# A change to a kernel

A Trainium2 kernel in raw Bass. Each change is traced through the code before it is run; then its result is given, and at the end why.

## The inputs

From the reference program:

~~~python
D_MODEL = 1024
BATCH = 1
SEQ = 256
DEPTH = 1
CHUNK = 64
N_META = 16
Q_BLOCK = 128
HEAD_DIM = 64
ROPE_DIM = HEAD_DIM // 4
ROPE_THETA = 500000.0
SB_HEADS = 8
DSA_HEADS = 8
KV_LATENT = 128
NOPE_DIM = HEAD_DIM - ROPE_DIM
IDX_HEADS = 8
IDX_DIM = 64
TOPK_MAX = 256
N_GROUPS = 4
EXP_PER_GROUP = 8
N_EXPERTS = N_GROUPS * EXP_PER_GROUP
TOP_E = 2
D_EXPERT = 512
EXPERT_BLOCK = 128
NORM_EPS = 1e-6
SB_W = SB_HEADS * HEAD_DIM
DSA_W = DSA_HEADS * HEAD_DIM
SPLITS = (SB_W, SB_W, SB_W, DSA_W, KV_LATENT, ROPE_DIM, IDX_HEADS * IDX_DIM, IDX_DIM, IDX_HEADS, D_MODEL, D_MODEL)
IN_WIDTH = 3 * SB_W + DSA_W + KV_LATENT + ROPE_DIM + IDX_HEADS * IDX_DIM + IDX_DIM + IDX_HEADS + 2 * D_MODEL
DEPTH_2 = 2
PAD = Q_BLOCK - N_META
N_A_LAYERS = DEPTH_2 // 2
N_B_LAYERS = DEPTH_2 - N_A_LAYERS
RMS_EPS = 1e-6
GN_EPS = 1e-5
ROPE_THETA_2 = 10000.0
MASK_VALUE = -1e30
RET_HEADS = 4
RET_QK_DIM = D_MODEL // RET_HEADS
RET_V_DIM = 2 * D_MODEL // RET_HEADS
MLA_HEADS = 8
def setup_inputs(seed=0):
    out = dict(first_inputs(seed))
    for name, value in second_inputs(seed + 1).items():
        if name != "x":
            out[name + "_2"] = value
    return out
def setup_inputs(seed=0):
    import zlib
    import numpy as np
    out = dict(_drawn_inputs(seed))
    spreads = {}
    factors = {'norm_ffn_g': 2.832,
     'b_group': 8.0,
     'b_router': 6.598,
     'norm_mix_g_2': 4.588,
     'norm_ffn_g_2': 4.977,
     'ret_gn_g_2': 8.0,
     'mla_norm_kv_g_2': 8.0,
     'mla_kv_a_norm_g_2': 8.0,
     'mla_q_a_norm_g_2': 8.0,
     'final_g_2': 2.786}
    for name, (base, spread) in spreads.items():
        noise = np.random.default_rng([zlib.crc32(name.encode()), seed]).standard_normal(out[name].shape)
        drawn = base * np.exp(spread * noise) if base else spread * noise
        out[name] = __import__('jax').numpy.asarray(drawn.astype(out[name].dtype))
    for name, factor in factors.items():
        out[name] = (out[name] * factor).astype(out[name].dtype)
    return out
~~~

## The kernel

This version passes the check below. Parts that the changes do not touch are left out, as marked.

~~~python
from contextlib import ExitStack
import numpy as np
import concourse.bass as bass
from concourse import mybir
F32 = mybir.dt.float32
F32R = mybir.dt.float32r
I32 = mybir.dt.int32
ALU = mybir.AluOpType
ACT = mybir.ActivationFunctionType
AX = mybir.AxisListType
P = 128
D = 1024
META = 16
SEQ = 256
T = META + SEQ
CHUNK = 64
KB = D // P
HEADS = 8
HD = 64
TOPK = min(256, SEQ // 4)
LAT = 128
# ... lines 22 to 82 left out
UNIT0 = {}
# ... lines 84 to 87 left out
    UNIT0[_name] = len(FREED)
# ... lines 89 to 102 left out
def program(nc, a, out):
# ... lines 104 to 107 left out
    RAW = [place(f"raw{i}", [4096], base0 + 16384 * i) for i in range(3)]
    WH = [place(f"wh{i}", [4096], base0 + 49152 + 16384 * i, F32R) for i in range(2)]
    WL = [place(f"wl{i}", [4096], base0 + 81920 + 16384 * i, F32R) for i in range(2)]
# ... lines 111 to 117 left out
    H, ident, ones, rot, cosw, sinw, gains, rs = fixed.values()
# ... lines 119 to 132 left out
    B = 4 * T
    UH = region("UH", [KB, T], 0, F32R)
    UL = region("UL", [KB, T], 8 * B, F32R)
    QA = region("QA", [4, T], 17408)
# ... lines 137 to 147 left out
    SQ = region("SQ", [KB, T], 48768)
# ... lines 149 to 168 left out
    RL = [region(f"RL{i}", [T], 74880 + B * i) for i in range(4)]
# ... lines 170 to 206 left out
    UMA = region("UMA", [T], 64384)
# ... lines 208 to 261 left out
    NEG2 = region("NEG2", [sum(MLA_KEYS)], 74304)
    PR2 = [region("PR2_first", [144], 75968), region("PR2_second", [T], 76544)]
    PT2 = [region(f"PT2{i}", [5 * P], 77632 + 2560 * i) for i in range(2)]
    SMALL2 = region("SMALL2", [8], 83840)
    OUT = region("OUT", [KB, T], 26112)
    with ExitStack() as ctx:
        def sem(name):
            return ctx.enter_context(nc.semaphore(name))
        PS = ctx.enter_context(nc.psum_tensor("PS", [P, 8, 512], F32))
# ... lines 271 to 276 stand in the diff
        freed = {"act": sem("freed_act"), "dve": sem("freed_dve")}
        act_step, dve_step, pool_step = sem("act_step"), sem("dve_step"), sem("pool_step")
        const_in, norm_in, h_in, h_in2, sb_in, bnd_in, dsa_in, moe_in, tab2_in, meta2_in, mla_in = (
            sem(x) for x in ("const_in", "norm_in", "h_in", "h_in2", "sb_in", "bnd_in", "dsa_in", "moe_in", "tab2_in", "meta2_in", "mla_in"))
        dec_in = [sem(f"dec_in{i}") for i in range(3)]
        sq_done, ssq_done, var_done, std_done, nrm_done, nhi_done, nlo_done = (
            sem(x) for x in ("sq_done", "ssq_done", "var_done", "std_done", "nrm_done", "nhi_done", "nlo_done"))
        rot_mm, rot_free, rot_done = sem("rot_mm"), sem("rot_free"), sem("rot_done")
        tt_mm, tt_done = sem("tt_mm"), sem("tt_done")
        gb_sig, sb_neg, sb_z, sb_l, sb_sp, sb_x, sb_e, sb_y, sb_yh, sb_yd = (
            sem(x) for x in ("gb_sig", "sb_neg", "sb_z", "sb_l", "sb_sp", "sb_x", "sb_e", "sb_y", "sb_yh", "sb_yd"))
        ix_mm, ix_relu, ix_used, ix_neg = sem("ix_mm"), sem("ix_relu"), sem("ix_used"), sem("ix_neg")
        kv_mm, kv_done, yb_mm, yb_done = sem("kv_mm"), sem("kv_done"), sem("yb_mm"), sem("yb_done")
        at_l, at_m, at_b, at_e, at_p, at_t, at_ca = (
            sem(x) for x in ("at_l", "at_m", "at_b", "at_e", "at_p", "at_t", "at_ca"))
        z_done, z_hi, z_lo = sem("z_done"), sem("z_hi"), sem("z_lo")
        rt_exp, rt_gd, rt_m = sem("rt_exp"), sem("rt_gd"), sem("rt_m")
        perm_done, tbl_done, ka_zero, diag_done = (
            sem(x) for x in ("perm_done", "tbl_done", "ka_zero", "diag_done"))
        xp_full = [sem(f"xp_full{i}") for i in range(9)]
        xd_done, xw_done, xh_done, xs_done, xt_done, xhid_done, xtr_done, xht_done, xy_done, xye_done, gt_done, xc_done = (
            sem(x) for x in ("xd_done", "xw_done", "xh_done", "xs_done", "xt_done", "xhid_done", "xtr_done",
                             "xht_done", "xy_done", "xye_done", "gt_done", "xc_done"))
        moe_hidden, moe_out, perm_half, dst_done, gt_half, slot_done = (
            sem(x) for x in ("moe_hidden", "moe_out", "perm_half", "dst_done", "gt_half", "slot_done"))
        rank_done, rank_free, rows_done, rows_read, xd_half, xw_half = (
            sem(x) for x in ("rank_done", "rank_free", "rows_done", "rows_read", "xd_half", "xw_half"))
        sq_first = sem("sq_first")
        xt_done = sem("tail_done")
        gsig_done = sem("gsig_done")
        rqk_done, rke_done, meta_hi, ms_step = (
            sem(x) for x in ("rqk_done", "rke_done", "meta_hi", "ms_step"))
        st_mm, st_done, vc_done, gr_done, rsum_done, rsq_done, gv_mm, gvar, gstd, rn_done, rhi_done, rlo_done = (
            sem(x) for x in ("st_mm", "st_done", "vc_done", "gr_done", "rsum_done", "rsq_done", "gv_mm",
                             "gvar", "gstd", "rn_done", "rhi_done", "rlo_done"))
        rlo_last = sem("rlo_last")
        hi_piece, lo_piece = sem("hi_piece"), sem("lo_piece")
        acc_done, rs_done, col_mm, col_done, msq_done, xm_done, g2_done, h_new, f_gate, gate_t, hg_done = (
            sem(x) for x in ("acc_done", "rs_done", "col_mm", "col_done", "msq_done", "xm_done", "g2_done",
                             "h_new", "f_gate", "gate_t", "hg_done"))
        out_done = [sem(f"out_done{i}") for i in range(2)]
        f_sig, f_hi, f_lo = (sem(x) for x in ("f_sig", "f_hi", "f_lo"))
        stored = sem("stored")
# ... lines 320 to 324 left out
        def sbank(s):
            return PS[:, 4 + s, :]
# ... lines 327 to 337 left out
        def _(sp):
            def load(dst, src, s):
                sp.dma_start(dst, src).then_inc(s, 16)
            def slab(n):
                if n >= 3:
                    sp.wait_ge(lo_done, n - 2)
                if FIRST_SLAB["ret_v"] <= n - 3 < FIRST_SLAB["ret_gate"]:
                    sp.wait_ge(unit_done, UNIT0["rv"] + 3 * (n - 3 - FIRST_SLAB["ret_v"]) + 1)
                name, blocks = SLABS[n]
# ... lines 347 to 367 stand in the diff
            load(WUV[:], a["w_uv"], dsa_in)
            load(WUK[:], a["w_uk"], dsa_in)
            sp.wait_ge(rot_done, 10)
            load(BND[:], a["bound"], bnd_in)
            sp.wait_ge(sb_yd, PAIRS)
            slab(11)
            sp.wait_ge(kv_mm, 7)
            sp.wait_ge(ix_neg, 2)
            slab(12)
            sp.wait_ge(yb_mm, 4)
            slab(13)
# ... lines 379 to 396 left out
            load(H[:, :, 0:META], a["meta2"], meta2_in)
            load(XPT[6][:], a["w13"][2, 0], xp_full[6])
            load(XPT[7][:], a["w13"][2, 1], xp_full[7])
            sp.wait_ge(ssq_done, 2)
# ... lines 401 to 421 left out
            for q in range(4):
                c = slice(1024 * q, 1024 * q + 1024)
                load(RAWX[:, c], a["ret_qk"][0][:, c], raw_first[q])
# ... lines 425 to 428 left out
            slab(N_FIRST + 1)
# ... lines 430 to 432 left out
            for n in range(N_FIRST + 2, FIRST_SLAB["ret_gate"] + 1):
                slab(n)
# ... lines 435 to 438 left out
            for n in range(FIRST_SLAB["ret_gate"] + 1, ahead):
                slab(n)
# ... lines 441 to 451 left out
            for half in range(2):
                k = slice(4 * half, 4 * half + 4)
                sp.wait_ge(out_done[half], 4)
# ... lines 455 to 457 left out
        def _(pe):
# ... lines 459 to 462 left out
            def product(g, n, at_, nk, xh, xl, ready={}, c0=0, bank=None):
                bank_free(g)
                bank = gbank(g) if bank is None else bank
                wh, wl = WH[n % 2], wl_of(n)
                for k in range(nk):
                    for sem_, count in ready.get(k, ()):
                        pe.wait_ge(sem_, count)
                    c = (at_ + k) * P
                    for j, (w, x) in enumerate(((wh, xh), (wh, xl), (wl, xh))):
                        mm = pe.matmul(bank[:, c0:T], w[:, c:c + P], x(k)[:, c0:],
                                       start=(k == 0 and j == 0), stop=(k == nk - 1 and j == 2))
                mm.then_inc(unit_done, 1)
            def slab_ready(n):
                pe.wait_ge(lo_done, n + 1)
            def token_major(g, n, nk, width, col, xh, xl, t0):
                bank_free(g)
                for k in range(nk):
                    c = k * width + col
                    for j, (x, w) in enumerate(((xh, WH[n % 2]), (xl, WH[n % 2]), (xh, wl_of(n)))):
# ... lines 482 to 484 left out
            def token_tail(g, n):
                bank_free(g)
                for k in range(KB):
                    j = k % 4
                    mm = pe.matmul(PS[32 * j:32 * j + 32, g % 4, 0:512], XT[:, k, :], raw(n)[:, 512 * k:512 * k + 512],
                                   start=(k < 4), stop=(k >= 4), skip_group_check=True)
                mm.then_inc(unit_done, 1)
            def keep_busy(bank, n):
                for _ in range(n):
                    pe.matmul(bank[:, 0:P], ones[:], ones[:], start=True, stop=True, skip_group_check=True)
            summed = [0]
            def turn(dst, src, m, n, first):
                if n < P:
                    return pe.matmul(dst, src, ident[0:m, 0:m], start=first, stop=True, skip_group_check=True)
                return pe.matmul(dst, src, ident[0:m, 0:m], start=first, stop=True, is_transpose=True,
                                 skip_group_check=True)
            def products_as_split(g, count, n, nk, xh, xl, parts, c0=0, before=lambda k: None):
                wh, wl = WH[n % 2], wl_of(n)
# ... lines 503 to 505 left out
                for k, u in order:
                    if k == 0:
                        bank_free(g + u)
                    if u == 0:
                        before(k)
                        if parts is not None:
                            pe.wait_ge(nhi_done, parts[0] + k + 1)
                            pe.wait_ge(nlo_done, parts[1] + k + 1)
# ... lines 514 to 519 left out
            def total(count, acc, bank, c0=0):
                pe.wait_ge(acc_done, count)
                pe.matmul(bank[:, c0:T], ones[:], acc[:, c0:], start=True, stop=True).then_inc(ssq_done, 1)
            def scale_columns(sem_, count):
                pe.wait_ge(sem_, count)
                for j, t0 in enumerate(TOK3):
                    mm = pe.matmul(sbank(3)[:, j:j + 1], rs[0:1, t0:t0 + P], ones[0:1, 0:1], start=(j == 0), stop=True,
                                   skip_group_check=True)
                for j in range(4):
                    mm = pe.matmul(PS[32 * j:32 * j + 32, 7, 3:4], rs[0:1, 240:272], ones[0:1, 0:1], start=False,
                                   stop=True, skip_group_check=True)
                mm.then_inc(col_mm, 1)
            U = (lambda k: UH[:, k, :]), (lambda k: UL[:, k, :])
            U1 = (lambda k: U1H[:, k, :]), (lambda k: U1L[:, k, :])
            U2 = (lambda k: U2H[:, k, :]), (lambda k: U2L[:, k, :])
# ... lines 535 to 557 stand in the diff
                token_major(UNIT0["va"] + j, 2, KB, 512, 0, *UT, t0)
            for n, name in ((3, "qb"), (4, "misc"), (5, "qi")):
                slab_ready(n)
                for u in range(4):
                    product(UNIT0[name] + u, n, 8 * u, KB, *U, c0=META if name[0] == "q" else 0)
            ROT = [(QB, j) for j in range(4)] + [(KR, None), (KI, None)] + [(QI, j) for j in range(4)]
            RAWS = [UNIT0["qb"] + j for j in range(4)] + [UNIT0["misc"] + 1, UNIT0["misc"] + 2] \
                + [UNIT0["qi"] + j for j in range(4)]
# ... lines 566 to 574 left out
            for n in range(6, 9):
                slab_ready(n)
                for u in range(4):
                    if 4 * (n - 6) + u == 11:
                        pe.wait_ge(rot_free, 7)
                        pe.wait_ge(in_scaled, 10)
                        for j, (q0, nk) in enumerate(QRY_TILES):
                            mm = pe.matmul(sbank(2)[:, 8 * j:8 * j + 8], WIT[0:8, q0:q0 + P], ident[0:8, 0:8],
                                           start=(j == 0), stop=True, skip_group_check=True)
                        mm.then_inc(tt_mm, 1)
                    product(UNIT0["ga"] + 4 * (n - 6) + u, n, 8 * u, KB, *U, c0=META)
                    if 4 * (n - 6) + u < 10:
                        rotate(4 * (n - 6) + u)
            def sb_scores(p):
# ... lines 589 to 591 left out
                for s in range(2):
                    pe.matmul(sbank(b + s)[:, 0:SBW], IDR[:], SBNEG[:], start=True, stop=False, skip_group_check=True)
                for j, (c, q, w) in enumerate(SB_COLS):
                    k0 = KEY_TILES[j][0]
                    for s in range(2):
                        r = slice(HD * s, HD * s + HD)
                        mm = pe.matmul(sbank(b + s)[:, c:c + w], KA[r, p, k0:k0 + P], QA[r, p, q:q + w],
                                       start=False, stop=True, skip_group_check=True)
                mm.then_inc(sb_z, 1)
            def sb_later(p):
                pe.wait_ge(sb_sp, p + 1)
                for s in range(2):
                    x, spl = sbank(2 * (p % 2) + s), SB_L[p % 2][:, s, :]
                    pe.matmul(x[:, 0:SBW], negu[:], spl, start=False, stop=False, skip_group_check=True)
                    for j, (c, q, w) in enumerate(SB_COLS):
                        for jj in range(j + 1, 3):
                            c2, q2, w2 = SB_COLS[jj]
                            mm = pe.matmul(x[:, c + q2 - q:c + q2 - q + w2], negones[:], spl[:, c2:c2 + w2],
                                           start=False, stop=True, skip_group_check=True)
                    mm.then_inc(sb_x, 1)
            def sb_values(p):
# ... lines 613 to 615 left out
                for j, (c, q, w) in enumerate(SB_COLS):
                    m = KEY_TILES[j][1]
                    for s in range(2):
                        r = slice(HD * s, HD * s + HD)
                        h = 2 * p + s
                        mm = pe.matmul(pair_bank(p)[r, q:q + w], VA[0:m, j, HD * h:HD * h + HD],
                                       SB_A[p % 2][0:m, s, c:c + w], start=(j == 0), stop=(j == 2),
                                       skip_group_check=True)
                mm.then_inc(sb_y, 1)
            def index_products(j0, n):
                for j in range(j0, j0 + n):
                    q0, nk = QRY_TILES[j // HEADS]
                    h = j % HEADS
                    r = slice(HD * (h % 2), HD * (h % 2) + HD)
# ... lines 630 to 760 left out
            def routed(k):
# ... lines 762 to 764 left out
                for t in range(NT):
                    mm = pe.matmul(sbank(1)[:, 36 * t:36 * t + 36], UM[:, k, META + P * t:META + P * t + P],
                                   small["WRT"][:, k, :], start=(k == 0 and t == 0), stop=(k == KB - 1),
                                   skip_group_check=True)
# ... lines 769 to 771 left out
                pe.wait_ge(sq_first, KB - 1 + KB - 2)
# ... lines 773 to 779 left out
                mm.then_inc(ssq_done, 1)
# ... lines 781 to 825 left out
            for t in range(NT):
                c = slice(NE * t, NE * t + NE)
                for tt in range(t):
                    pe.matmul(sbank(3)[:, c], ones[:], MM[:, tt, :], start=False, stop=False,
                              skip_group_check=True)
                mm = pe.matmul(sbank(3)[:, c], utri[:], MM[:, t, :], start=(t == 0), stop=True,
                               skip_group_check=True)
# ... lines 833 to 835 left out
            pe.matmul(sbank(1)[:, 0:NE], CB[0:NE, :], utri[0:NE, 0:NE], start=True, stop=True,
                      skip_group_check=True)
            pe.matmul(sbank(1)[0:NE, NE:NE + 1], utri[0:NE, 0:NE], CC[0:NE, 1:2], start=False, stop=False,
                      skip_group_check=True)
            pe.matmul(sbank(1)[0:NE, NE:NE + 1], ident[0:NE, 0:NE], CC[0:NE, 1:2], start=False, stop=True,
                      skip_group_check=True).then_inc(rank_done, 1)
# ... lines 842 to 870 left out
            def hidden(i, s, first=False):
                x, loads = buffers(i, s)
                pe.wait_ge(xht_done, i + (s + 1))
                for half in range(2):
                    if first and half == 1:
                        pe.wait_ge(xw_done, 2)
                    pe.wait_ge(xp_full[3 * x + half], loads)
                    for k in range(4):
                        for j in range(4):
                            mm = pe.matmul(PS[32 * j:32 * j + 32, 5 + s, 0:2 * P],
# ... lines 881 to 883 left out
                                           skip_group_check=True)
                mm.then_inc(xh_done, 1)
            def turned(i, s):
                pe.wait_ge(xhid_done, i + (s + 1))
                pe.matmul(PS[:, 5 + s, 2 * P:3 * P], HID[s][:], ident[:], start=True, stop=True,
                          skip_group_check=True).then_inc(xtr_done, 1)
# ... lines 890 to 950 left out
            def first_units(us, k):
                wh, wl = wh_of(N_FIRST), wl_of(N_FIRST)
                pe.wait_ge(nhi_done, 8 + k + 1)
                pe.wait_ge(nlo_done, 8 + k + 1)
# ... lines 955 to 961 left out
            def both_norms(k):
                pe.wait_ge(sq_done, 16 + k + 1)
                mm = pe.matmul(sbank(0)[:, META:T], G2[:, k, :], SQ3[:, k, META:], start=(k == 0), stop=(k == KB - 1))
                if k == KB - 1:
                    mm.then_inc(ssq_done, 1)
# ... lines 967 to 1105 left out
            pe.wait_ge(nlo_done, 8 * 5)
            pe.wait_ge(nhi_done, 8 * 5)
# ... lines 1108 to 1134 left out
            pe.wait_ge(nhi_done, 8 * 5 + 10)
# ... lines 1136 to 1186 left out
            def mla_weighted(h):
# ... lines 1188 to 1192 left out
                elif h == 4:
                    pe.wait_ge(freed["act"], FREED[UNIT0["vb2"]][1])
                o, pt, c = gbank(g), PT2[h % 2], slice(h * P, (h + 1) * P)
                pe.matmul(o[:, 0:2 * P], VM[:, 0, c], pt[:, 0:2 * P], start=True, stop=False, skip_group_check=True)
                pe.matmul(o[:, 0:P], VM[0:16, 1, c], pt[0:16, 2 * P:3 * P], start=False, stop=False,
                          skip_group_check=True)
                pe.matmul(o[:, P:2 * P], VM[0:112, 1, c], pt[0:112, 3 * P:4 * P], start=False, stop=False,
                          skip_group_check=True)
                pe.matmul(o[:, P:2 * P], VM[0:32, 2, c], pt[0:32, 4 * P:5 * P], start=False, stop=True,
                          skip_group_check=True).then_inc(unit_done, 1)
            def out_part(u, k0, k1):
# ... lines 1204 to 1207 left out
                for k in range(k0, k1):
                    pe.wait_ge(freed["dve"], FREED[UNIT0[f"om{k}"]][1])
                    c = (KB * u + k) * P
                    for j, (w, x) in enumerate(((WH[n % 2], OMH), (WH[n % 2], OML), (wl_of(n), OMH))):
# ... lines 1212 to 1217 left out
            for i, (h, t) in enumerate(MLA_STEPS):
# ... lines 1219 to 1226 left out
                elif i == 14:
                    out_part(1, 0, 6)
                elif i == 15:
# ... lines 1230 to 1237 left out
            for m in range(3, KB):
                if m == 4:
                    slab_ready(n + 1)
                product(UNIT0["mo"] + m, n + m // 4, 8 * (m % 4), KB,
# ... lines 1242 to 1244 left out
            pe.matmul(sbank(0)[:, META:T], ones[:], NACC[:, META:], start=True, stop=False)
            pe.wait_ge(sq_done, 16 + 50)
            pe.matmul(sbank(0)[:, META:T], ones[:], NSQ[:, 1, META:], start=False, stop=True).then_inc(ssq_done, 1)
        @block.scalar
        def _(act):
# ... lines 1250 to 1257 left out
            def hi(n):
                act.wait_ge(raw_full[n % 3], loads(n))
                if n >= 2:
                    act.wait_ge(unit_done, SLAB_UNITS[n - 2])
                w = SLABS[n][1] * P
                act.activation(WH[n % 2][:, 0:w], raw(n)[:, 0:w], ACT.Copy).then_inc(hi_done, 1)
            def read_out(g, dst, func=ACT.Copy, rows=slice(0, P), cols=slice(0, T), bank=None, **kw):
                act.wait_ge(unit_done, g + 1)
                bank = gbank(g) if bank is None else bank
                act.activation(dst, bank[rows, cols], func, **kw).then_inc(freed["act"], 1)
            norms = [0]
            def hi_part(n, q):
                if n == N_FIRST:
                    act.wait_ge(raw_first[q], 16 * 2)
                elif q == 0:
                    act.wait_ge(raw_full[n % 3], loads(n))
                    act.wait_ge(unit_done, SLAB_UNITS[n - 2])
                w = SLABS[n][1] * P // 4
                c = slice(w * q, w * q + w)
                act.activation(wh_of(n)[:, c], raw(n)[:, c], ACT.Copy)\
                    .then_inc(hi_piece if q < 3 else hi_done, 1)
            def squares(dst, src, nb=1):
                act.activation(dst, src, ACT.Square).then_inc(sq_done, nb)
            def square_of_sum(dst, name, m, c0=0):
                act.wait_ge(freed["dve"], FREED[UNIT0[name] + m][1])
                squares(dst[:, m, c0:], H[:, m, c0:])
            def root_mean(dst, sums, n, eps):
                c = GAINS[eps]
                return act.activation(dst, sums, ACT.Sqrt, scale=1.0 / n, bias=gains[:, c:c + 1])
            def std(n, t=rs, bank=0, eps="eps", c0=0):
                norms[0] += 1
                act.wait_ge(ssq_done, norms[0])
                root_mean(t[:, c0:], sbank(bank)[:, c0:T], n, eps).then_inc(std_done, 1)
            def scaled(dst, src, gain, k, c0=0):
                c = GAINS[gain] + k
                act.activation(dst, src, ACT.Copy, scale=gains[:, c:c + 1]).then_inc(nhi_done, 1)
            ring = [0]
            def ring_square(src, c0=0):
                j = ring[0]
                ring[0] += 1
                if j >= 2:
                    act.wait_ge(acc_done, 8 + j - 1)
                act.activation(NSQ[:, j % 2, c0:], src, ACT.Square).then_inc(sq_done, 1)
            def hi_of_first(n, q):
# ... lines 1302 to 1323 stand in the diff
            act.wait_ge(col_mm, 1)
            act.activation(RCOL[:], sbank(3)[:, 0:4], ACT.Copy).then_inc(col_done, 1)
            act.wait_ge(col_done, 1)
            for j in range(3):
                if j < 2:
                    read_out(UNIT0["va"] + j, VA[:, j, :], cols=slice(0, 512), scale=RCOL[:, j:j + 1])
                else:
                    read_out(UNIT0["va"] + j, VA[0:32, j, :], rows=slice(96, P), cols=slice(0, 512), scale=RCOL[96:P, j:j + 1])
            hi(4)
            for u in range(4):
                read_out(UNIT0["qb"] + u, QB[:, u, META:], cols=slice(META, T))
            hi(5)
            for u, dst in enumerate((CKV, KR, KI, WIT)):
                read_out(UNIT0["misc"] + u, dst[:])
            hi(6)
            for u in range(4):
                read_out(UNIT0["qi"] + u, QI[:, u, META:], cols=slice(META, T))
            hi(7)
            def gates(n, us=range(4)):
                for u in us:
                    k = 4 * (n - 6) + u
                    read_out(UNIT0["ga"] + k, (GA if k < KB else GB)[:, k % KB, META:], cols=slice(META, T))
# ... lines 1346 to 1349 left out
            act.activation(SBNEG[:], SBM[:], ACT.Copy).then_inc(sb_neg, 1)
            act.activation(IDR[:], ident[:], ACT.Copy).then_inc(sb_neg, 1)
            gates(6)
            hi(8)
            gates(7)
            sigmoids(GA, 0)
            hi(9)
            gates(8, range(3))
            act.wait_ge(tt_mm, 1)
            act.activation(WI[:], sbank(2)[:, 0:16].rearrange("p (t h) -> p t h", h=8), ACT.Copy).then_inc(tt_done, 1)
# ... lines 1360 to 1363 left out
            def sb_log(p):
# ... lines 1365 to 1367 left out
                link(act.activation(L[:], L[:], ACT.Exp, scale=-1.0))
                act.activation(L[:], L[:], ACT.Ln, bias=1.0).then_inc(sb_l, 1)
            def index_relu(j0, n):
                for j in range(j0, j0 + n):
# ... lines 1372 to 1375 left out
                    act.activation(RL[j % 4][:, 0:nk], index_bank(j)[:, 0:nk], ACT.Relu).then_inc(ix_relu, 1)
# ... lines 1377 to 1382 left out
            def sb_high(p):
                act.wait_ge(sb_y, p + 1)
                act.activation(YAH[:, p, META:], pair_bank(p)[:, META:T], ACT.Copy).then_inc(sb_yh, 1)
            def expanded_keys(p, count):
                act.wait_ge(kv_mm, count)
                act.activation(KH[:, p, :], sbank(p)[:, 0:T], ACT.Copy).then_inc(kv_done, 1)
            def expanded_values(j, count):
                m = DSA_KEYS[j][1]
                act.wait_ge(kv_mm, count)
                act.activation(VH[0:m, j, :], value_bank(j)[0:m, :], ACT.Copy).then_inc(kv_done, 1)
            def last_gate(u):
                read_out(UNIT0["gb"] + 4 + u, GB[:, 4 + u, META:], cols=slice(META, T), bank=last_gate_bank(u))
# ... lines 1395 to 1443 left out
            for i, (h, t) in enumerate(DSA_STEPS):
# ... lines 1445 to 1454 left out
                act.activation(pt[0:16, (3 + t) * P:(4 + t) * P], b[0:16, 2 * P:3 * P], ACT.Copy).then_inc(at_ca, 1)
# ... lines 1456 to 1462 left out
            for m in range(8):
                act.wait_ge(z_done, m + 1)
                act.activation(ZH[:, m, META:], ZT[:, m % 4, META:], ACT.Copy).then_inc(z_hi, 1)
# ... lines 1466 to 1471 left out
            act.wait_ge(ssq_done, norms[0])
            root_mean(small["RSC"][:], sbank(1)[:, 72:72 + NT], D, "eps").then_inc(std_done, 1)
            act.wait_ge(rt_gd, 1)
            for t in range(NT):
                for half in range(2):
                    c = slice(512 * half, 512 * half + 512)
                    read_out(UNIT0["utok"] + 2 * t + half, UTOK[:, t, c], cols=slice(0, 512),
                             scale=small["RSC"][:, t:t + 1])
# ... lines 1480 to 1495 left out
            act.activation(MSQ[:], H[:, :, 0:META], ACT.Square).then_inc(msq_done, 1)
# ... lines 1497 to 1499 left out
            def turned(i, s):
                act.wait_ge(xtr_done, i + (s + 1))
                act.activation(HT[s][:], PS[:, 5 + s, 2 * P:3 * P], ACT.Copy).then_inc(xht_done, 1)
            def outputs(i, s):
                act.wait_ge(xy_done, i + (s + 1))
                act.wait_ge(xc_done, i + (s + 1))
                act.activation(YS[s][:], PS[:, 7, 0:2 * P], ACT.Copy).then_inc(xye_done, 1)
# ... lines 1507 to 1526 left out
            act.activation(UH[:, :, 0:META], XM[:], ACT.Copy).then_inc(meta_hi, 1)
# ... lines 1528 to 1539 left out
            for m in range(KB):
                act.wait_ge(moe_out, m + 1)
                act.activation(UH[:, m, META:], H[:, m, META:], ACT.Copy, scale=GFG[:, m:m + 1]).then_inc(nhi_done, 1)
                act.activation(SQ3[:, m, META:], H[:, m, META:], ACT.Square).then_inc(sq_done, 1)
# ... lines 1544 to 1546 left out
            act.wait_ge(ssq_done, norms[0])
# ... lines 1548 to 1553 left out
            act.activation(RCOL[:], sbank(3)[:, 0:4], ACT.Copy).then_inc(col_done, 1)
# ... lines 1555 to 1588 left out
            for h in range(RH):
# ... lines 1590 to 1593 left out
                for v in range(4):
                    act.wait_ge(rn_done, 4 * h + v + 1)
                    act.activation(RHI[:, 4 * h + v, :], RSQ[h % 2][:, v, :], ACT.Copy).then_inc(rhi_done, 1)
# ... lines 1597 to 1605 left out
            def ffn(layer, c0=0):
# ... lines 1607 to 1610 left out
                def high_hidden(p):
                    act.wait_ge(freed["dve"], FREED[UNIT0[f"up{layer}"] + 2 * p + 1][1])
                    act.activation(hidden_tiles(layer, p)[0][:, c0:], FU[p % 2][:, c0:], ACT.Copy).then_inc(f_hi, 1)
# ... lines 1614 to 1655 left out
            act.activation(RCOL[:], sbank(3)[:, 0:4], ACT.Copy).then_inc(col_done, 1)
# ... lines 1657 to 1675 left out
            for i, (h, t) in enumerate(MLA_STEPS):
# ... lines 1677 to 1682 left out
                if t == 0:
                    act.activation(pt[:, 0:P], b[:, 0:P], ACT.Copy)
                    act.activation(pt[0:16, 2 * P:3 * P], b[0:16, P:2 * P], ACT.Copy).then_inc(at_ca, 1)
                else:
                    act.activation(pt[:, 0:4 * P].rearrange("p (j q) -> p j q", j=2)[:, :, P:2 * P],
                                   b[:, 0:2 * P].rearrange("p (j q) -> p j q", j=2), ACT.Copy)
                    act.activation(pt[0:32, 4 * P:5 * P], b[0:32, 2 * P:3 * P], ACT.Copy).then_inc(at_ca, 1)
                for name in MLA_FILL.get(i, ()):
                    if name[:2] == "vb":
                        values(UNIT0[name], int(name[2:]), slice(512, 1024))
                for name, q in MLA_PIECES.get(i, ()):
                    hi_part(FIRST_SLAB[name], q)
            for s in range(2):
                for u in range(4):
                    m = 4 * s + u
                    act.wait_ge(freed["dve"], FREED[UNIT0["mo"] + m][1])
                    ring_square(H[:, m, late], META)
                    scaled(U1H[:, m, late], H[:, m, late], "ffn1", m)
                    if u == 3 and s == 0:
                        hi(FIRST_SLAB["mla_o"] + 2)
            ffn(1, META)
            n = FIRST_SLAB["down1"]
            for s in range(8):
                if n + s + 2 < len(SLABS):
                    hi(n + s + 2)
                act.wait_ge(h_new, 8 + s + 1)
                ring_square(H[:, s, late], META)
                c = GAINS["final2"] + s
                act.activation(HG[:, s, late], H[:, s, late], ACT.Copy, scale=gains[:, c:c + 1]).then_inc(hg_done, 1)
                if s == 6:
                    act.activation(GFG[:, 0:1], ones[:, 0:1], ACT.Sqrt)
            std(D, c0=META)
        @block.vector
        def _(dve):
# ... lines 1717 to 1721 left out
            def lo(n):
                dve.wait_ge(hi_done, n + 1)
                w = SLABS[n][1] * P
                dve.tensor_tensor(wl_of(n)[:, 0:w], raw(n)[:, 0:w], WH[n % 2][:, 0:w].bitcast(F32),
                                  ALU.subtract).then_inc(lo_done, 1)
            pieces = [0]
            def lo_part(n, q):
# ... lines 1729 to 1734 left out
                c = slice(w * q, w * q + w)
                ins = dve.tensor_tensor(wl_of(n)[:, c], raw(n)[:, c], wh_of(n)[:, c].bitcast(F32), ALU.subtract)
# ... lines 1737 to 1745 left out
            def add_to_h(g, m, c0=0):
                dve.wait_ge(unit_done, g + 1)
                freeing(dve.tensor_tensor(H[:, m, c0:], gbank(g)[:, c0:T], H[:, m, c0:], ALU.add))
# ... lines 1749 to 1754 left out
            def remainder(dst, src, high, gain, k):
                c = GAINS[gain] + k
                return dve.scalar_tensor_tensor(out=dst, in0=src, scalar=gains[:, c:c + 1], in1=high.bitcast(F32),
                                                op0=ALU.mult, op1=ALU.subtract)
            def lo_of_first(n, q):
                c = slice(1024 * q, 1024 * q + 1024)
                if q < 3:
                    dve.wait_ge(hi_first, 3 * n + q + 1)
                else:
# ... lines 1764 to 1777 stand in the diff
            link(dve.tensor_tensor(cosw[:], cosw[:], rs[:], ALU.mult))
            link(dve.tensor_tensor(sinw[:], sinw[:], rs[:], ALU.mult))
            ROT_BANKS = (1, 0, 1, 2, 3)
            def rotated(j, t, scratch, c0=0):
                t = t[:, c0:] if j < 10 else t
                dve.wait_ge(rot_mm, j + 1)
                dve.tensor_tensor(scratch[j % 2][:, c0:], sbank(j % 4 if j < 10 else ROT_BANKS[j - 10])[:, c0:T], sinw[:, c0:],
                                  ALU.mult).then_inc(rot_free, 1)
# ... lines 1786 to 1789 left out
            for n in range(6, 9):
                for j in range(4 * (n - 6), min(4 * (n - 6) + 4, 10)):
                    rotated(j, ROT[j], ROT_T, 0 if j in (4, 5) else META)
                if n < 8:
                    lo(n + 2)
# ... lines 1795 to 1798 left out
            def index_scores(j0, n):
                for j in range(j0, j0 + n):
# ... lines 1801 to 1804 left out
                    if h:
                        dve.wait_ge(ix_used, j)
                        dve.scalar_tensor_tensor(out=sc, in0=RL[j % 4][:, 0:nk], scalar=WI[:, t, h:h + 1], in1=sc,
                                                 op0=ALU.mult, op1=ALU.add).then_inc(ix_used, 1)
                    else:
                        dve.tensor_scalar(sc, RL[j % 4][:, 0:nk], WI[:, t, h:h + 1], None, ALU.mult)\
# ... lines 1811 to 1825 left out
            def sb_out(p):
                dve.wait_ge(sb_yh, p + 1)
                dve.tensor_tensor(YAL[:, p, META:], pair_bank(p)[:, META:T], YAH[:, p, META:].bitcast(F32),
                                  ALU.subtract).then_inc(sb_yd, 1)
# ... lines 1830 to 1841 left out
            for _ in range(2):
                take_best(0)
            index_scores(10, 2)
            for _ in range(3):
# ... lines 1846 to 1875 left out
            def dsa_maxima(i):
# ... lines 1877 to 1885 left out
                dve.tensor_scalar(SMALL[:, 4 + i % 4:5 + i % 4], mx, -HD ** -0.5, None, ALU.mult).then_inc(at_b, 1)
# ... lines 1887 to 1925 left out
            for m in range(8):
# ... lines 1927 to 1929 left out
                dve.tensor_scalar(UM[:, m, META:], H[:, m, META:], gains[:, c:c + 1], None, ALU.mult).then_inc(nrm_done, 1)
# ... lines 1931 to 1935 left out
            LG, RSC = q["LG"], q["RSC"]
# ... lines 1937 to 1968 left out
            dve.tensor_tensor(q["M2"][:], q["M2"][:], q["M1"][:], ALU.subtract).then_inc(rt_exp, 1)
# ... lines 1970 to 2078 left out
            def split_of_sum(m):
                dve.wait_ge(nhi_done, 8 + m + 1)
                dve.scalar_tensor_tensor(out=UL[:, m, META:], in0=H[:, m, META:], scalar=GFG[:, m:m + 1],
                                         in1=UH[:, m, META:].bitcast(F32), op0=ALU.mult, op1=ALU.subtract)\
                    .then_inc(nlo_done, 1)
            def add_experts(m):
                dve.tensor_tensor(H[:, m, META:], gbank(m // 2)[:, SEQ * (m % 2):SEQ * (m % 2) + SEQ],
                                  H[:, m, META:], ALU.add).then_inc(moe_out, 1)
# ... lines 2087 to 2127 left out
            for h in range(RH):
                lo(n + RH + h + 2)
                for u, j in enumerate((2, 0, 1)):
                    dve.wait_ge(freed["act"], FREED[UNIT0["rv"] + 3 * h + u][1])
                    dve.tensor_scalar(RVV[h][:, j, :], RVV[h][:, j, :], float(RV), VSUM[:, 3 * h + j:3 * h + j + 1],
                                      ALU.mult, ALU.subtract).then_inc(vc_done, 1)
# ... lines 2134 to 2186 left out
            for s in range(4):
                for u in range(2):
                    m = 2 * s + u
                    add_to_h(UNIT0["rwo"] + m, m)
                    if m:
                        dve.wait_ge(nhi_done, 16 + m)
                        remainder(UL[:, m - 1, :], H[:, m - 1, :], UH[:, m - 1, :], "ffn0", m - 1).then_inc(nlo_done, 1)
                if s < 3:
                    lo(n + s + 2)
            dve.wait_ge(nhi_done, 24)
            remainder(UL[:, 7, :], H[:, 7, :], UH[:, 7, :], "ffn0", 7).then_inc(nlo_done, 1)
# ... lines 2198 to 2215 left out
            def scaled_sum(layer, s, c0=0):
# ... lines 2217 to 2220 left out
                dve.tensor_tensor(H[:, s, c0:], FT[s % 2][:, c0:], H[:, s, c0:], ALU.add).then_inc(h_new, 1)
            ffn(0)
            n = FIRST_SLAB["down0"]
            for s in range(8):
                scaled_sum(0, s)
                if s:
                    dve.wait_ge(nhi_done, 24 + s)
                    remainder(UL[:, s - 1, :], H[:, s - 1, :], UH[:, s - 1, :], "kv", s - 1).then_inc(nlo_done, 1)
                if s < 7:
                    lo(n + s + 2)
            dve.wait_ge(nhi_done, 32)
            remainder(UL[:, 7, :], H[:, 7, :], UH[:, 7, :], "kv", 7).then_inc(nlo_done, 1)
            late = slice(META, T)
            for k in range(KB):
                dve.wait_ge(nhi_done, 32 + k + 1)
                remainder(U2L[:, k, late], H[:, k, late], U2H[:, k, late], "mix1", k).then_inc(nlo_done, 1)
            n = FIRST_SLAB["kv_c"]
            lo(n + 1)
            def latent(g, k, high, low, gain, c, count):
                dve.wait_ge(nhi_done, count)
# ... lines 2241 to 2262 left out
            lo(FIRST_SLAB["q_r"])
# ... lines 2264 to 2266 left out
            lo(FIRST_SLAB["q_a"])
# ... lines 2268 to 2274 left out
            def late_out(name):
                if name[:2] == "qn":
                    scaled_out(UNIT0[name], QN[:, int(name[2:]), late], RQS, late)
                elif name[:2] == "kn":
                    scaled_out(UNIT0[name], KN[:, int(name[2:]), :], rs, slice(0, T))
            base = attn[0]
            def mla_maxima(i):
# ... lines 2282 to 2290 left out
                dve.tensor_scalar(SMALL2[:, 2 + i % 2:3 + i % 2], mx, -(P + HD) ** -0.5, None, ALU.mult)\
# ... lines 2292 to 2295 left out
            for i, (h, t) in enumerate(MLA_STEPS):
# ... lines 2297 to 2303 left out
                if t == 0 and h:
                    split_out(UNIT0[f"om{h - 1}"], slice(0, P), OMH[:, h - 1, META:], OML[:, h - 1, META:], SEQ)
# ... lines 2306 to 2311 left out
            split_out(UNIT0["om7"], slice(0, P), OMH[:, 7, META:], OML[:, 7, META:], SEQ)
            n = FIRST_SLAB["mla_o"]
            lo_part(n + 1, 3)
            for s in range(2):
                for u in range(4):
                    m = 4 * s + u
                    add_to_h(UNIT0["mo"] + m, m, META)
                    if m:
                        dve.wait_ge(nhi_done, 50 + m)
                        remainder(U1L[:, m - 1, late], H[:, m - 1, late], U1H[:, m - 1, late], "ffn1", m - 1)\
                            .then_inc(nlo_done, 1)
                if s == 0:
                    lo(n + 2)
            dve.wait_ge(nhi_done, 58)
            remainder(U1L[:, 7, late], H[:, 7, late], U1H[:, 7, late], "ffn1", 7).then_inc(nlo_done, 1)
            ffn(1, META)
            n = FIRST_SLAB["down1"]
            for s in range(8):
                scaled_sum(1, s, META)
                if n + s + 2 < len(SLABS):
                    lo(n + s + 2)
            inverse(c0=META)
            for k in OUT_DVE:
                dve.wait_ge(hg_done, k + 1)
                dve.tensor_tensor(OUT[:, k, META:], HG[:, k, META:], rs[:, META:], ALU.mult)\
                    .then_inc(out_done[k // 4], 1)
        @block.gpsimd
        def _(pool):
# ... lines 2340 to 2345 stand in the diff
                if k > 1:
                    pool.wait_ge(sq_first, k - 1)
                pool.tensor_tensor(UMA[:], UMA[:] if k > 1 else SQ[:, 0, :], SQ[:, k, :], ALU.add).then_inc(sq_first, 1)
            pool.wait_ge(rs_first, 1)
            for u in range(4):
                scaled_by_norm(UNIT0["qa"] + u, QA[:, u, :], META)
            for u in range(4):
                scaled_by_norm(UNIT0["ka"] + u, KA[:, u, 0:T])
# ... lines 2354 to 2362 left out
            for m in range(8):
                pool.wait_ge(z_hi, m + 1)
                pool.tensor_tensor(ZL[:, m, META:], ZT[:, m % 4, META:], ZH[:, m, META:].bitcast(F32), ALU.subtract)\
                    .then_inc(z_lo, 1)
            for k in range(1, KB - 1):
                pool.wait_ge(sq_done, 8 + k + 1)
                if k > 1:
                    pool.wait_ge(sq_first, KB - 1 + k - 1)
                pool.tensor_tensor(UMA[:, META:], (UMA[:] if k > 1 else UMT[:, 0, :])[:, META:], UMT[:, k, META:],
                                   ALU.add).then_inc(sq_first, 1)
            pool.wait_ge(tbl_done, 1)
            for k in range(KB):
                c = GAINS["final"] + k
                ins = pool.tensor_scalar(G2[:, k, :], ones[:], gains[:, c:c + 1], gains[:, c:c + 1], ALU.mult, ALU.mult)
# ... lines 2377 to 2382 left out
            pool.tensor_tensor(XM[:], H[:, :, 0:META], gains[:, c2:c2 + KB].unsqueeze(2).broadcast_to([P, KB, META]),
# ... lines 2384 to 2407 left out
            pool.tensor_tensor(XT[:], H[:, :, 240:272], GFG[:].unsqueeze(2).broadcast_to([P, KB, 32]), ALU.mult)\
# ... lines 2409 to 2418 left out
            for k in range(4 * (RH - 1)):
                h, v = k // 4, k % 4
                pool.wait_ge(rhi_done, k + 1)
                pool.tensor_tensor(RLO[h][:, v, :], RSQ[h % 2][:, v, :], RHI[:, k, :].bitcast(F32), ALU.subtract)\
# ... lines 2423 to 2429 left out
            pool.wait_ge(ssq_done, 4)
# ... lines 2431 to 2439 left out
            pool.wait_ge(ssq_done, 6)
            accumulate(NACC, ring, 8, None, META)
            ffn(1, META)
            pool.wait_ge(ssq_done, 9)
# ... lines 2444 to 2517 left out
def layout(x):
# ... lines 2519 to 2530 left out
    parts = np.split(w, np.cumsum([512, 512, 512, 512, LAT, 16, 512, HD, HEADS, D, D])[:-1], axis=1)
    qa, ka, va, qb, ckv, kr, qi, ki, wi, ga, gb = parts
# ... lines 2533 to 2563 left out
    qa = np_["mla_w_q_a_2"][0]
# ... lines 2565 to 2588 left out
~~~

## The check

Each version is built for the chip and then run in the instruction-level simulator with its race detector on. The run must end, and the outputs must be finite and agree with the reference within bounds. A version can fail by a data race, a semaphore race, a deadlock, NaN or inf, wrong values, a read of memory that it has not written, or a refusal by the build. The simulator fills memory that was never written with NaN and refuses most reads of bytes that still belong to an earlier tile.

## Change 1, to the kernel above

~~~diff
--- before.py
+++ after.py
@@ -271,6 +271,7 @@
         raw_full = [sem(f"raw_full{i}") for i in range(3)]
         raw_first = [sem(f"raw_first{i}") for i in range(4)]
         hi_first, lo_first, rs_first, in_scaled = sem("hi_first"), sem("lo_first"), sem("rs_first"), sem("in_scaled")
+        raw_half, hi_half, lo_half, warm_in = sem("raw_half"), sem("hi_half"), sem("lo_half"), sem("warm_in")
         hi_done = sem("hi_done")
         lo_done = sem("lo_done")
         unit_done = sem("unit_done")
@@ -347,21 +348,24 @@
                 load(raw(n)[:, 0:blocks * P], a[name][n - FIRST_SLAB[name]], raw_full[n % 3])
             load(gains[:], a["gains"], h_in)
             load(H[:, 0:4, :], a["h_first"][:, 0:4, :], h_in)
+            load(RAW[0][:, 0:512], a["w_in_qa"][0][:, 0:512], raw_half)
+            load(RAW[0][:, 512:1024], a["w_in_qa"][0][:, 512:1024], raw_first[0])
             load(H[:, 4:8, :], a["h_first"][:, 4:8, :], h_in2)
-            for q in range(4):
+            for q in range(1, 4):
                 c = slice(1024 * q, 1024 * q + 1024)
                 load(RAW[0][:, c], a["w_in_qa"][0][:, c], raw_first[q])
             load(ones[:], a["c_ones"], norm_in)
             slab(1)
+            slab(2)
+            slab(3)
             load(ident[:], a["c_ident"], const_in)
             load(rot[:], a["rot_dsa"], const_in)
             load(cosw[:], a["cos_dsa"], const_in)
             load(sinw[:], a["sin_dsa"], const_in)
-            slab(2)
             load(SBM[:], a["sb_mask"], sb_in)
             load(negu[:], a["c_negu"], sb_in)
             load(negones[:], a["c_negones"], sb_in)
-            for n in range(3, 11):
+            for n in range(4, 11):
                 slab(n)
             sp.wait_ge(lo_done, 10)
             load(ADM[:], a["adm"], dsa_in)
@@ -535,23 +539,28 @@
             UT = (lambda k, t: UH[:, k, t:t + P]), (lambda k, t: UL[:, k, t:t + P])
             TOK3 = (0, 128, 144)
             summed[0] = KB
+            pe.wait_ge(warm_in, 1)
+            for _ in range(12):
+                pe.matmul(sbank(0)[:, 0:P], RL[0][:, 0:P], RL[0][:, 0:P], start=True, stop=True, skip_group_check=True)
             for u in range(4):
-                if u < 3:
+                if u == 0:
+                    pe.wait_ge(lo_half, 1)
+                elif u < 3:
                     pe.wait_ge(lo_first, u + 1)
                 else:
                     slab_ready(0)
-                product(UNIT0["qa"] + u, 0, 8 * u, KB, *U,
-                        {k: ((nhi_done, k + 1), (nlo_done, k + 1)) for k in range(KB)} if u == 0 else {}, META)
-                if u == 2:
-                    pe.wait_ge(norm_in, 16)
-                    pe.wait_ge(sq_first, KB - 1)
-                    pe.matmul(sbank(0)[:, 0:T], ones[:], UMA[:], start=True, stop=True).then_inc(ssq_done, 1)
+                parts = {k: ((nhi_done, k + 1), (nlo_done, k + 1)) + (((lo_first, 1),) if k == 4 else ()) for k in range(KB)}
+                product(UNIT0["qa"] + u, 0, 8 * u, KB, *U, parts if u == 0 else {}, META)
             for u in range(4):
                 if u < 3:
                     pe.wait_ge(lo_first, 3 + u + 1)
                 else:
                     slab_ready(1)
                 product(UNIT0["ka"] + u, 1, 8 * u, KB, *U)
+                if u == 0:
+                    pe.wait_ge(norm_in, 16)
+                    pe.wait_ge(sq_first, KB - 1)
+                    pe.matmul(sbank(0)[:, 0:T], ones[:], UMA[:], start=True, stop=True).then_inc(ssq_done, 1)
             scale_columns(rs_first, 1)
             slab_ready(2)
             for j, t0 in enumerate(TOK3):
@@ -1302,22 +1311,33 @@
                 c = slice(1024 * q, 1024 * q + 1024)
                 act.activation(WH[n][:, c], RAW[n][:, c], ACT.Copy).then_inc(hi_first if q < 3 else hi_done, 1)
             act.wait_ge(h_in, 16 * 2)
-            for k in range(KB):
-                if k == 4:
-                    act.wait_ge(h_in2, 16)
+            for k in range(4):
                 scaled(UH[:, k, :], H[:, k, :], "mix", k)
-            for q in range(4):
+            for half in range(2):
+                c = slice(512 * half, 512 * half + 512)
+                act.wait_ge((raw_half, raw_first[0])[half], 16)
+                act.activation(WH[0][:, c], RAW[0][:, c], ACT.Copy).then_inc((hi_half, hi_first)[half], 1)
+            act.wait_ge(h_in2, 16)
+            for k in range(4, KB):
+                scaled(UH[:, k, :], H[:, k, :], "mix", k)
+            for q in range(1, 4):
                 act.wait_ge(raw_first[q], 16)
                 hi_of_first(0, q)
-                squares(SQ[:, 2 * q, :], H[:, 2 * q, :])
-                squares(SQ[:, 2 * q + 1, :], H[:, 2 * q + 1, :])
+                squares(SQ[:, 2 * q - 2, :], H[:, 2 * q - 2, :])
+                squares(SQ[:, 2 * q - 1, :], H[:, 2 * q - 1, :])
+            squares(SQ[:, 6, :], H[:, 6, :])
+            squares(SQ[:, 7, :], H[:, 7, :])
+            def first_out(u):
+                read_out(UNIT0["qa"] + u, QA[:, u, META:], cols=slice(META, T), scale=HD ** -0.5)
+            first_out(0)
+            first_out(1)
             act.wait_ge(raw_full[1], loads(1))
             for q in range(4):
                 hi_of_first(1, q)
+            first_out(2)
+            first_out(3)
+            hi(2)
             std(D)
-            for u in range(4):
-                read_out(UNIT0["qa"] + u, QA[:, u, META:], cols=slice(META, T), scale=HD ** -0.5)
-            hi(2)
             for u in range(4):
                 read_out(UNIT0["ka"] + u, KA[:, u, 0:T])
             hi(3)
@@ -1764,14 +1784,24 @@
                     dve.wait_ge(hi_done, n + 1)
                 dve.tensor_tensor(WL[n][:, c], RAW[n][:, c], WH[n][:, c].bitcast(F32),
                                   ALU.subtract).then_inc(lo_first if q < 3 else lo_done, 1)
-            for k in range(KB):
+            for k in range(4):
                 dve.wait_ge(nhi_done, k + 1)
                 remainder(UL[:, k, :], H[:, k, :], UH[:, k, :], "mix", k).then_inc(nlo_done, 1)
-            for n in range(2):
-                for q in range(4):
-                    lo_of_first(n, q)
+            for half in range(2):
+                c = slice(512 * half, 512 * half + 512)
+                dve.wait_ge((hi_half, hi_first)[half], 1)
+                dve.tensor_tensor(WL[0][:, c], RAW[0][:, c], WH[0][:, c].bitcast(F32), ALU.subtract)\
+                    .then_inc((lo_half, lo_first)[half], 1)
+            for k in range(4, KB):
+                dve.wait_ge(nhi_done, k + 1)
+                remainder(UL[:, k, :], H[:, k, :], UH[:, k, :], "mix", k).then_inc(nlo_done, 1)
+            for q in range(1, 4):
+                lo_of_first(0, q)
+            for q in range(4):
+                lo_of_first(1, q)
+            lo(2)
             scale_of_first()
-            for n in range(2, 8):
+            for n in range(3, 8):
                 lo(n)
             dve.wait_ge(const_in, 16 * 4)
             dve.wait_ge(rs_first, 1)
@@ -2340,6 +2370,7 @@
             def scaled_by_norm(g, t, c0=0):
                 pool.wait_ge(freed["act"], FREED[g][1])
                 pool.tensor_tensor(t[:, c0:], t[:, c0:], rs[:, c0:], ALU.mult).then_inc(in_scaled, 1)
+            pool.memset(RL[0][:, 0:P], 1.0).then_inc(warm_in, 1)
             pool.memset(KA[:, :, T:], 0.0).then_inc(ka_zero, 1)
             for k in range(1, KB):
                 pool.wait_ge(sq_done, k + 1)
~~~

### Trace

1. Hunks, in order.
 - Semaphores: `raw_half`, `hi_half`, `lo_half`, `warm_in` are added.
 - SP: quarter 0 of `RAW[0]` is loaded as two 512-column pieces on `raw_half` and `raw_first[0]`. `slab(2)` and `slab(3)` move ahead of the `ident`, `rot`, `cosw`, `sinw` loads.
 - PE: 12 warm-up matmuls from `RL[0]` into `sbank(0)`. Unit 0 waits on `lo_half`, then `lo_first` at k=4. The sum-of-squares matmul moves from after qa unit 2 to after ka unit 0.
 - ACT: norms 0–3, two halves of `WH[0]`, norms 4–7, quarters 1–3 with shifted squares. The qa read-outs and `hi(2)` move ahead of `std(D)`.
 - DVE: matching order, with `lo(2)` before `scale_of_first()`.
 - Pool: a memset of `RL[0][:, 0:P]`, incrementing `warm_in`.

2. Semaphore count. The printed list sums to 152 in the old code: 14 up to `unit_done`, 2 freed, 3 steps, and the rest down to `stored`. With four more it is 156. The Trainium skill's overview gives 256 per NeuronCore, of which some are reserved, so there is likely room.

3. Loads of slab 0. `raw_half` gets one DMA of 16, and ACT waits for 16, the full count. `raw_first[0]` gets one DMA of 16 here and another much later, and the later `hi_part` waits for `16 * 2`. That total is as before: the old quarter 0 also gave 16. Columns 0–511, 512–1023, then quarters 1–3 from `range(1, 4)` cover all 4096. Nothing is left unread or unwritten.

4. Does `slab(3)` overwrite `RAW[0]` too early, or stall SP for ever? It waits `lo_done >= 1`. That increment comes from `lo_of_first(0, 3)`, which waits `hi_done >= 1`. ACT has read all of `RAW[0]` by then: DVE itself waited for `hi_half`, `hi_first` 1, 2, 3 and `hi_done` 1 in turn. DVE's own earlier reads precede on its strict FIFO. What feeds `lo_done` 1 is gains, both parts of H, and slab 0, all issued before `slab(3)`. `ones` and `slab(1)` also precede it. SP therefore resumes.

5. Who needs `ident`, `rot`, `cosw`, `sinw` before SP gets past that wait? The printed DVE wait `const_in, 16 * 4` sits after `lo(7)`, and `lo(7)` needs slab 7, which SP issues after the constants. PE's first matmuls use `ones` and `rs` only, with `norm_in` loaded before. `slab(4)` waits `lo_done` 2 and `slab(5)` waits 3; DVE reaches 3 in `lo(2)`. No circle closes here.

6. `hi_first` by hand: half 1 gives 1, quarters 1 and 2 of slab 0 give 2 and 3, and quarter 3 goes to `hi_done` 1. Slab 1 gives 4, 5, 6 and `hi_done` 2. DVE's `3 * n + q + 1` asks 2, 3, then 4, 5, 6; the half loop asks `hi_half` 1 and `hi_first` 1. These agree. `lo_first` follows the same: 1 from half 1, 2, 3, then 4, 5, 6.

7. PE unit 0 uses `c = (0 + k) * P`: k=0..3 reads columns 0–511, behind `lo_half` 1; k=4..7 reads 512–1023, behind `(lo_first, 1)` attached at k=4. WH is ordered too, since the DVE instruction that increments first waited for ACT's copy. Units 1 and 2 wait `lo_first` 2 and 3, and unit 3 waits `lo_done` 1. The tuple expression parenthesises its conditional, so k≠4 adds an empty tuple and k=4 adds one pair. UH and UL k are guarded by `nhi_done` and `nlo_done` at k+1.

8. ACT against DVE in the prologue. ACT: `nhi_done` 1–4, `hi_half` 1, `hi_first` 1, wait `h_in2`, `nhi_done` 5–8. DVE: remainders 0–3, two halves, remainders 4–7. ACT never waits on DVE there. H blocks 4–7 are read by DVE after `nhi_done` 5, which follows `h_in2`.

9. Squares: q=1 makes 0, 1; q=2 makes 2, 3; q=3 makes 4, 5; then 6, 7. `sq_done` reaches 8 in index order, so Pool's `sq_done, k + 1` still means block k is written. `sq_first` ends at 7 = KB − 1, which PE awaits.

10. Could the earlier `first_out(0)` and `first_out(1)` deadlock? They wait for the first two units. Those need `lo_half`, `lo_first` 1 and 2, whose ACT inputs are already issued. ACT then does slab 1; ka unit 0 needs bank 0 freed (done) and `lo_first` 4. ka unit 2 reuses qa unit 2's bank, freed by `first_out(2)`, which only needs qa unit 2. The order of read-outs on ACT is still qa 0–3, ka 0–3, so the `FREED` counts keep their meaning.

11. `std(D)` waits `ssq_done` 1, now after ka unit 0. ACT has finished `hi_of_first(1, q)`, all four `first_out` and `hi(2)` by then. `hi(2)` needs `raw_full[2]`, issued before SP's stall, and `unit_done >= SLAB_UNITS[0]`, the four qa units, which protects `WH[0]`. ka unit 0 needs none of what follows `std`. DVE `lo(2)` waits `hi_done` 3, which precedes `std`, so `scale_of_first()` comes after with no circular wait. Writing the low half of slab 2 is safe because `hi_done` 3 implies the qa units ended.

12. Removed waits: PE's `norm_in` and `sq_first` waits moved along with the matmul. No wait was dropped with the hunk. QA spans 17408–21760 and SQ 48768–57472; UMA is 64384–65472. The earlier write of QA therefore does not touch bytes Pool still sums or PE still reads.

13. Warm-up: Pool writes `RL[0][:, 0:128]` before PE's `warm_in` wait, and only those columns are read, so no NaN enters. Operands are F32 in SBUF, 128 by 128, output 512 bytes of PSUM bank 4; the shape matches `keep_busy`. Pool writes SBUF, not PSUM. Bank 4 has no other user until the sum-of-squares matmul, by the same engine with `start=True`. Per the Trainium skill's TensorE page, matmuls start and end in program order, so `ssq_done` covers them.

14. Does anything else share bytes 74880–75392 early? Of the printed regions, NEG2 and PR2 overlap but are used far later. Writers of RL such as `index_relu` come behind matmuls that follow the warm-up on PE. `WUV` and `ADM` load behind `lo_done` 10, long after PE passed it. The placements of `SBM`, `negu` and `negones` are in lines left out; these DMAs wait only on `lo_done` 1, which does not cover the warm-up reads. The printed lines show no overlap, and `negu` and `negones` serve the stick-breaking pairs beside the index work that uses RL.

15. Weighing: all counters balance, each moved wait has an earlier producer, and each buffer reuse has its wait. The riskiest new access is PE's read of `RL[0]`, closed by `pe.wait_ge(warm_in, 1)`; its only open side is the unprinted placement of the mask tiles. The forecast is that the version will pass.

Verdict before the run: it passes the check (chance of passing: 83 in 100).

### Result

The version passed the check.

## Why change 1 passed

A near version failed with a semaphore race:

~~~text
SemaphoreRace: Activation (I-9421) waits for semaphore $103 raw_first0 >= 16, which can be met by SP (I-312) (incremented it to 16) and also by SP (I-313) (incremented it to 32): on hardware the wait may pass after either.
~~~

From that version to this one:

~~~diff
--- before.py
+++ after.py
@@ -272,5 +272,5 @@
         raw_first = [sem(f"raw_first{i}") for i in range(4)]
         hi_first, lo_first, rs_first, in_scaled = sem("hi_first"), sem("lo_first"), sem("rs_first"), sem("in_scaled")
-        hi_half, lo_half, warm_in = sem("hi_half"), sem("lo_half"), sem("warm_in")
+        raw_half, hi_half, lo_half, warm_in = sem("raw_half"), sem("hi_half"), sem("lo_half"), sem("warm_in")
         hi_done = sem("hi_done")
         lo_done = sem("lo_done")
@@ -349,5 +349,5 @@
             load(gains[:], a["gains"], h_in)
             load(H[:, 0:4, :], a["h_first"][:, 0:4, :], h_in)
-            load(RAW[0][:, 0:512], a["w_in_qa"][0][:, 0:512], raw_first[0])
+            load(RAW[0][:, 0:512], a["w_in_qa"][0][:, 0:512], raw_half)
             load(RAW[0][:, 512:1024], a["w_in_qa"][0][:, 512:1024], raw_first[0])
             load(H[:, 4:8, :], a["h_first"][:, 4:8, :], h_in2)
@@ -1278,5 +1278,5 @@
             def hi_part(n, q):
                 if n == N_FIRST:
-                    act.wait_ge(raw_first[q], 16 * (2 if q else 3))
+                    act.wait_ge(raw_first[q], 16 * 2)
                 elif q == 0:
                     act.wait_ge(raw_full[n % 3], loads(n))
@@ -1316,5 +1316,5 @@
             for half in range(2):
                 c = slice(512 * half, 512 * half + 512)
-                act.wait_ge(raw_first[0], 16 * half + 16)
+                act.wait_ge((raw_half, raw_first[0])[half], 16)
                 act.activation(WH[0][:, c], RAW[0][:, c], ACT.Copy).then_inc((hi_half, hi_first)[half], 1)
             act.wait_ge(h_in2, 16)
~~~

The riskiest spot is quarter 0 of `RAW[0]`, now two DMAs that ACT consumes separately. In the near version both pieces raised `raw_first[0]`, and ACT waited `16 * half + 16`. The message says that the wait for 16 can be met by I-312, which brought the count to 16, and also by I-313, which brought it to 32.

The rule comes from the message and from the Trainium skill's DMA page. A DMA's 16 increments are posted by engines that finish independently, so two DMAs in flight on one semaphore can reach 16 before the first has fully landed. The page reports stale data on trn2 for such sharing. This kernel on a chip: not run.

Here piece 0 goes to `raw_half` and piece 1 to `raw_first[0]`. ACT waits `(raw_half, raw_first[0])[half], 16`, so each wait has one possible DMA. `raw_first[0]` is raised again only by the `RAWX` load. SP issues that after `sp.wait_ge(ssq_done, 2)`, and the first `ssq_done` needs squares that ACT makes after its own wait at 16. `hi_part` therefore asks `16 * 2`, where the near version asked 48 for q = 0. The near version's other edits, the early slabs and the warm-up, also stand here and drew no report.

The trace in hindsight. The forecast was right. Step 3 decided it: one DMA per semaphore at the first waits, with the second `raw_first[0]` increment coming later. It did not name the `ssq_done` wait that keeps that increment later.

Step 14 is false where it says "NEG2 and PR2 overlap" bytes 74880–75392: `PR2_first` starts at 75968, beyond them and at the end of `RL[0]` (74880 + 1088). Of the printed regions with offsets, only NEG2, from 74304, can reach them.

Step 5 is false as written where it says that PE's first matmuls use `ones` and `rs` only: the first are the warm-up on `RL[0]` and the qa products on `WH`, `WL`, `UH` and `UL`. None of these reads `ident` or `rot`, so its conclusion stands. The semaphore total of 152 recounts correctly. Step 14 also left open the unprinted placement of `SBM`, `negu` and `negones`. The pass settles that doubt for the simulator: no race was reported there.

To carry over. When one load is split so that its pieces can be consumed early, check that each piece with a wait of its own has its own semaphore, unless the other increments of a shared one are ordered after that wait or after the increments that it counts, and recount every later wait on the semaphore that is reused.
